# A change to a kernel

A Trainium2 kernel in raw Bass. Each change is traced through the code before it is run; then its result is given, and at the end why.

## The inputs

From the reference program:

~~~python
D_MODEL = 1024
BATCH = 1
SEQ = 512
DEPTH = 2
CHUNK = 64
D_MIX = D_MODEL
HEAD_DIM = 64
N_Q_HEADS = 8
N_KV_HEADS = 2
GQA_GROUP = N_Q_HEADS // N_KV_HEADS
D_ATTN = N_Q_HEADS * HEAD_DIM
D_KV = N_KV_HEADS * HEAD_DIM
WINDOW = 128
WINDOW_CHUNKS = WINDOW // CHUNK
ROPE_THETA = 10000.0
D_LRU = D_MIX - D_ATTN
LRU_BLOCKS = 8
LRU_BLOCK_DIM = D_LRU // LRU_BLOCKS
LRU_CONV_WIDTH = 4
LRU_C = 8.0
D_IN_PROJ = D_ATTN + 2 * D_KV + 2 * D_LRU
D_FF = 3 * D_MODEL
FFN_CONV_WIDTH = 3
N_MOD = 6
NORM_EPS = 1e-6
MASK_VALUE = -1e30
kernel_name = "hybrid_swa_sink_rglru_convffn_sandwich_adaln"
~~~

The reference program's inputs, by name, type and shape:

~~~text
x: float32 [1, 512, 1024]
c: float32 [1, 1024]
positions: int32 [1, 512]
ada_w: float32 [2, 1024, 6144]
ada_b: float32 [2, 6144]
mix_pre_g: float32 [2, 1024]
mix_post_g: float32 [2, 1024]
w_in: float32 [2, 1024, 1792]
attn_sinks: float32 [2, 8]
lru_conv_w: float32 [2, 4, 512]
lru_conv_b: float32 [2, 512]
lru_w_a: float32 [2, 8, 64, 64]
lru_b_a: float32 [2, 512]
lru_w_x: float32 [2, 8, 64, 64]
lru_b_x: float32 [2, 512]
lru_lambda: float32 [2, 512]
grp_g_attn: float32 [2, 512]
grp_g_lru: float32 [2, 512]
w_out: float32 [2, 1024, 1024]
ffn_pre_g: float32 [2, 1024]
ffn_post_g: float32 [2, 1024]
ffn_w_up: float32 [2, 1024, 6144]
ffn_conv_w: float32 [2, 3, 6144]
ffn_conv_b: float32 [2, 6144]
ffn_w_down: float32 [2, 3072, 1024]
~~~

## The kernel

This version passes the check below. Parts that the changes do not touch are left out, as marked.

~~~python
import numpy as np
import concourse.bass as bass
from concourse import mybir
from contextlib import ExitStack
P = 128
DEPTH, SEQ, D = 2, 512, 1024
CHUNK, HD, NQ, NKV = 64, 64, 8, 2
D_ATTN, D_LRU = 512, 512
DFF = 3072
EPS = 1e-6
MASK = -1e30
THETA = 10000.0
KT = D // P
AT, LT = D_ATTN // P, D_LRU // P
QT = SEQ // P
PAIRS = DFF // P
GROUPS = PAIRS // KT
PROJ = ["x"] * LT + ["k"] + ["q"] * AT + ["v"] + ["g"] * LT
NPROJ = len(PROJ)
NOUT = KT
GSTEP = 3 * KT
NCH = NPROJ + NOUT + GROUPS * GSTEP
NMOD = 6
CONVW = 4
FCONV = 3
SLOTS = [2 * (s % 4) + s // 4 for s in range(NQ)]
COLS = {}
# ... lines 28 to 34 left out
NPAR = _at
TWO_PI = 6.283185307179586
def _parts(value, bits, n):
    out = []
    for i in range(n):
        if i == n - 1:
            out.append(float(np.float32(value)))
        else:
            q = 2.0 ** (np.floor(np.log2(value)) - bits + 1)
            part = float(np.floor(value / q) * q)
            out.append(part)
            value -= part
    return out
PI_PARTS = _parts(TWO_PI, 11, 3)
ROUND_MAGIC = float(1.5 * 2 ** 23)
COARSE = 1024.0
class Tally:
    def __init__(self, sem):
        self.sem, self.n, self.marks = sem, 0, 0
    def mark(self, instruction):
        instruction.then_inc(self.sem, 1)
        self.n = self.n + 1
        self.marks += 1
GRP = 6
SLOTS_W = 6
PE_SHIFT = 4
SLAB = GRP * P
IN_GRP_BANKS = [0, 1, 2, 3, 4, 5]
UP_GRP_BANKS = [0, 1, 2, 3, 4, 6]
def build(nc, A):
    fp32, fp32r, i32 = mybir.dt.float32, mybir.dt.float32r, mybir.dt.int32
    ALU, ACT, AX = mybir.AluOpType, mybir.ActivationFunctionType, mybir.AxisListType
    ctx = ExitStack()
    with ctx:
        top = [(nc.sbuf_base + 31) // 32 * 32]
        def at(name, shape, offset, dt=fp32):
            return nc.alloc_sbuf_tensor_at("sb_" + name, shape, dt, offset=offset)
        def sb(name, shape, dt=fp32):
            here = top[0]
            size = 4
            for d in shape[1:]:
                size *= d
            top[0] = (here + size + 31) // 32 * 32
            return at(name, shape, here, dt)
        def sem(name):
            return ctx.enter_context(nc.semaphore(name))
# ... lines 81 to 84 left out
        I = sb("I", [P, 4, SEQ])
# ... lines 86 to 92 left out
        raw_at = top[0]
        raw = sb("raw", [P, SLOTS_W * KT * P])
        wL = at("wL", [P, SLOTS_W * KT * P], raw_at, fp32r)
        wH = sb("wH", [P, SLOTS_W * KT * P], fp32r)
        csb = sb("csb", [P, D])
        par = sb("par", [P, DEPTH, NPAR])
        mod = sb("mod", [P, DEPTH * NMOD, KT])
        fac = sb("fac", [P, DEPTH, 4, KT])
        gw = sb("gw", [P, 2 * LT, P])
        ones = sb("ones", [P, P])
        ident = sb("ident", [P, P])
        R = sb("R", [P, 4, SEQ])
# ... lines 105 to 113 left out
        tiny = sb("tiny", [P, 104])
        spl = sb("spl", [P, DEPTH, LT])
        nspl = sb("nspl", [P, DEPTH, LT])
        sp1 = sb("sp1", [P, DEPTH, LT])
        sp2 = sb("sp2", [P, DEPTH, LT])
        sp3 = sb("sp3", [P, DEPTH, LT])
        assert top[0] <= nc.sbuf_usable_end, top[0]
        ps = ctx.enter_context(nc.psum_tensor("ps", [P, 8 * SEQ], fp32))
        def bank(b, n=1):
            return ps[:, b * SEQ:(b + n) * SEQ]
        def xt(j):
            return x[:, j * SEQ:(j + 1) * SEQ]
        def yt(j):
            return y[:, j * SEQ:(j + 1) * SEQ]
        def rt(j):
            return R[:, j % 4, :]
        vwf = vw[:, :, :].rearrange("p a b -> p (a b)")
        vT = ssqv[:, :]
        Rf = R[:, :, :].rearrange("p a b -> p (a b)")
        scores = [work[:, :], Rf[:, 0:2 * SEQ]]
        probsT = [scr[:, :], Rf[:, 2 * SEQ:4 * SEQ]]
        sqb = [sq[:, :], work[:, SEQ:2 * SEQ]]
        xsqb = [sq[:, :], work[:, SEQ:2 * SEQ], work[:, 0:SEQ], ssq]
        presq = [scr[:, :], vwf, work[:, :], vwf]
        ada_slots = [adaw[:, 0, :], adaw[:, 1, :], vwf, scr[:, :]]
        def slot(n):
            return n % SLOTS_W
        def chunk_of(t, n):
            s = slot(n)
            return t[:, s * KT * P:(s + 1) * KT * P]
        def slab_of(t, kt):
            return t[:, kt * SLAB:(kt + 1) * SLAB]
        def block_of(t, n, kt):
            if n < GRP:
                return t[:, kt * SLAB + n * P:kt * SLAB + (n + 1) * P]
            return t[:, slot(n) * KT * P + kt * P:slot(n) * KT * P + (kt + 1) * P]
        def w_no(n):
            return n - GRP + 1
        def cols_bank(m):
            return bank(1 if m in (norm_no(0, 0), norm_no(1, 0)) else 7)
        def pcol(l, name, i=0):
            c = COLS[name] + i
            return par[:, l, c:c + 1]
        mx = [tiny[:, 0:8], tiny[:, 8:16]]
        den = [tiny[:, 16:24], tiny[:, 24:32]]
        es = [tiny[:, 32:40], tiny[:, 40:48]]
        eps = tiny[:, 56:57]
        sign = tiny[:, 57:58]
        freq = tiny[:, 58:59]
        sd8 = tiny[:, 48:56]
        rs8 = tiny[:, 88:96]
        csil = tiny[:, 64:72]
        craw = tiny[:, 72:80]
        ctmp = tiny[:, 80:88]
        gain1 = tiny[:, 96:104]
        w_in = [sem(f"w_in{i}") for i in range(SLOTS_W)]
        slab_in = [sem(f"slab_in{i}") for i in range(KT)]
        slab_hi, slab_lo, group_kt = sem("slab_hi"), sem("slab_lo"), sem("group_kt")
        w_hi, w_lo = sem("w_hi"), sem("w_lo")
        chunk_done = sem("chunk_done")
        stage_in = [sem(f"stage_in{i}") for i in range(2 * KT)]
        ada_in = [sem(f"ada_in{i}") for i in range(4)]
        ada_used = sem("ada_used")
        csil_ready, csil_mm, csb_ready = sem("csil_ready"), sem("csil_mm"), sem("csb_ready")
        shift_mm, shift_ready = sem("shift_mm"), sem("shift_ready")
        early_in, params_in, gw_in = sem("early_in"), sem("params_in"), sem("gw_in")
        x_in = [sem(f"x_in{i}") for i in range(4)]
        consts = sem("consts")
        dve_self, act_self = sem("dve_self"), sem("act_self")
        c_exp, sp_exp, sp_recip, sp_ready = sem("c_exp"), sem("sp_exp"), sem("sp_recip"), sem("sp_ready")
        presq_ready, presq_used, pool_self = sem("presq_ready"), sem("presq_used"), sem("pool_self")
        ang_ready, sin_ready, rope_ready = sem("ang_ready"), sem("sin_ready"), sem("rope_ready")
        ssq_ready, cols_ready, sd_ready = sem("ssq_ready"), sem("cols_ready"), sem("sd_ready")
        lru_summed = sem("lru_summed")
        rs_ready, rb_ready = sem("rs_ready"), sem("rb_ready")
        xsq_ready, xsq_used, sd_row, sd_cols = sem("xsq_ready"), sem("xsq_used"), sem("sd_row"), sem("sd_cols")
        xsum_ready, x_done2 = sem("xsum_ready"), sem("x_done2")
        sq_ready, sq_used = sem("sq_ready"), sem("sq_used")
# ... lines 192 to 209 left out
        NORMS = 5
        def norm_no(l, k):
            return 1 + l * NORMS + k
        X_NORMS = [norm_no(0, 2), norm_no(0, 4), norm_no(1, 2)]
        COL_NORMS = [m for m in range(norm_no(1, 3) + 1) if m not in X_NORMS]
        XSUM = 0
        X_DVE = [0, 2, 5, 7]
        X_POOL = [j for j in range(KT) if j not in X_DVE]
        def x_new(l, k, j):
            mine, s_ = (X_DVE, x_done2) if j in X_DVE else (X_POOL, x_done)
            return s_, (2 * l + k) * len(mine) + mine.index(j) + 1
        RB_BANK = [2, 4, 5, 6, 6]
        def conv_no(l, k):
            return KT + l * 3 * KT + k * KT
        LO_POOL = [1, 3, 5, 6]
        LO_DVE = [j for j in range(KT) if j not in LO_POOL]
        def lo_part(k0, j):
            mine, s_ = (LO_POOL, lo_ready2) if j in LO_POOL else (LO_DVE, lo_ready)
            return s_, k0 // KT * len(mine) + mine.index(j) + 1
        def biased_before(k0):
            k = k0 // KT
            return k - (k + 1) // 3 if k else 0
        def sq_no(l, k):
            return l * 2 * KT + k * KT
        def proj_release(l, i):
            dve_kinds = "xkq"
            if PROJ[i] in dve_kinds:
                per = sum(k in dve_kinds for k in PROJ)
                return acc_dve, l * per + sum(k in dve_kinds for k in PROJ[:i + 1])
            per = sum(k not in dve_kinds for k in PROJ)
            return acc_act, l * per + sum(k not in dve_kinds for k in PROJ[:i + 1])
        def in_bank(i):
            return IN_GRP_BANKS[i] if i < GRP else 6 + i % 2
        def gate_banks(j):
            return [(0, 1), (0, 1), (2, 3), (0, 1)][j]
        def up_bank(u):
            return UP_GRP_BANKS[u] if u < GRP else u % 4
        FIRST_G = NPROJ - LT
        FFN0 = NPROJ + NOUT
        def up_no(g, c):
            return FFN0 + g * GSTEP + c
        def down_no(g, j):
            return FFN0 + g * GSTEP + 2 * KT + j
        UNITS = {}
        _u = 2 * KT
        for _i in range(GRP, NPROJ):
            UNITS[_i] = [_u]
            _u += 1
        for _j in range(NOUT):
            UNITS[NPROJ + _j] = [_u, _u + 1]
            _u += 2
        for _g in range(GROUPS):
# ... lines 262 to 264 left out
            for _j in range(KT if _g < GROUPS - 1 else 0):
                UNITS[down_no(_g, _j)] = [_u, _u + 1]
                _u += 2
        assert _u == DEPTH * NMOD * KT, _u
        UNIT0 = 2 * KT - PE_SHIFT
        def unit_slot(u):
            return u % 2 if u < 3 * KT else u % 4
        def unit_fill(u):
            return sum(1 for v in range(2 * KT, u + 1) if unit_slot(v) == unit_slot(u))
        def unit_after(u):
            later = [v for v in range(u + 1, DEPTH * NMOD * KT) if unit_slot(v) == unit_slot(u)]
            return later[0] if later else None
        @block.sync
        def _(sp):
            sp.dma_start(craw, A["c"]).then_inc(early_in, 16)
            sp.dma_start(freq, A["inv_freq"]).then_inc(early_in, 16)
            sp.dma_start(sq[:, :].bitcast(i32), A["pos"]).then_inc(early_in, 16)
            part = KT * SEQ // 4
            for h in range(4):
                sp.dma_start(x[:, h * part:(h + 1) * part], A["x"][:, h * part:(h + 1) * part]).then_inc(x_in[h], 16)
            sp.dma_start(par[:, :, :], A["par"].rearrange("l p c -> p l c")).then_inc(params_in, 16)
            for kt in range(KT):
                sp.dma_start(stage[:, 2 * kt, :], A["ada"][KT + kt]).then_inc(stage_in[2 * kt], 16)
                sp.dma_start(stage[:, 2 * kt + 1, :], A["ada"][kt]).then_inc(stage_in[2 * kt + 1], 16)
                sp.dma_start(slab_of(raw, kt), A["w0"][kt]).then_inc(slab_in[kt], 16)
            sp.dma_start(gw[:, :, :], A["gw"][0]).then_inc(gw_in, 16)
            def refill(n):
                if n >= DEPTH * NCH:
                    return
                if n < 2 * GRP:
                    sp.wait_ge(*[(group_kt, 2), (group_kt, 3), (group_kt, 4), (group_kt, 6),
                                 (chunk_done, GRP), (chunk_done, GRP)][slot(n)])
                else:
                    sp.wait_ge(chunk_done, n - SLOTS_W + 1)
                sp.dma_start(chunk_of(raw, n), A["w"][n]).then_inc(w_in[slot(n)], 16)
            def ada_fill(u):
                sp.dma_start(ada_slots[unit_slot(u)], A["ada"][u]).then_inc(ada_in[unit_slot(u)], 16)
            for n in range(GRP, 2 * GRP):
                refill(n)
            sp.wait_ge(ada_used, UNIT0)
            ada_fill(2 * KT)
            ada_fill(2 * KT + 1)
            for l in range(DEPTH):
                for i in range(NCH):
                    if l == 0 and i < GRP:
                        continue
                    refill(l * NCH + i + SLOTS_W)
                    if l == 0 and i in UNITS:
                        for u in UNITS[i]:
                            nxt = unit_after(u)
                            if nxt is not None:
                                sp.wait_ge(ada_used, UNIT0 + u - 2 * KT + 1)
                                ada_fill(nxt)
                        if i == NPROJ - 1:
                            sp.wait_ge(o_mm, QT)
                            ada_fill(3 * KT + 2)
                            ada_fill(3 * KT + 3)
            for j in range(KT):
                sp.wait_ge(*x_new(DEPTH - 1, 1, j))
                sp.dma_start(A["out"][:, j * SEQ:(j + 1) * SEQ], xt(j)).then_inc(stored, 16)
            sp.wait_ge(stored, 16 * KT)
        @block.gpsimd
        def _(pool):
            made = 0
            def const(tile, value):
                nonlocal made
                nc.gpsimd.memset(tile, value).then_inc(consts, 1)
                made += 1
                pool.wait_ge(consts, made)
            const(ident[:, :], 0.0)
            const(ones[:, :], 1.0)
            const(eps, EPS)
            const(kd[:, :, 0:CHUNK], 0.0)
            for q4 in range(4):
                const(sign[32 * q4:32 * q4 + 32, :], -1.0 if q4 % 2 == 0 else 1.0)
            nc.gpsimd.affine_select(out=ident[:, :], in_=ident[:, :], compare_op=ALU.not_equal, fill=1.0,
                                    base=0, pattern=[[-1, P]], channel_multiplier=1).then_inc(consts, 1)
            GTT, GTS = nc.gpsimd.tensor_tensor, nc.gpsimd.tensor_scalar
            W = Tally(pool_self)
            def link(ins):
                W.mark(ins)
                pool.wait_ge(pool_self, W.n)
            pool.wait_ge(sin_ready, 2)
            link(GTS(sinT[:, :], sinT[:, :], sign, 0.0, ALU.mult, ALU.add))
            link(GTT(cosT[:, :], cosT[:, :], cosT[:, :], ALU.mult))
            GTS(cosT[:, :], cosT[:, :], -2.0, 1.0, ALU.mult, ALU.add).then_inc(rope_ready, 1)
            def lo_tiles(k0, dst, hi, biased, src):
                for j in LO_POOL:
                    if biased:
                        pool.wait_ge(pool_hi, biased_before(k0) * len(LO_POOL) + LO_POOL.index(j) + 1)
                    else:
                        pool.wait_ge(hi_ready, k0 + j + 1)
                    GTT(dst[:, j, :], src(j), hi[:, j, :].bitcast(fp32), ALU.subtract).then_inc(lo_ready2, 1)
            lo_tiles(0, hL, hH, True, rt)
            pool.wait_ge(sp_recip, 1)
            lam = par[:, :, COLS["lam"]:COLS["lam"] + LT]
            s1, s2, s3 = sp1[:, :, :], sp2[:, :, :], sp3[:, :, :]
            link(GTT(s2, s2, s1, ALU.mult))
            link(GTT(s1, s2, s2, ALU.mult))
            link(GTS(s3, s1, 1.0 / 17, 1.0 / 15, ALU.mult, ALU.add))
            for k in range(13, 0, -2):
                link(GTT(s3, s3, s1, ALU.mult))
                link(GTS(s3, s3, 1.0 / k, 1.0, ALU.add, ALU.mult))
            link(GTT(s3, s3, s2, ALU.mult))
            link(GTS(s1, lam, -0.5, 0.0, ALU.mult, ALU.max))
            link(GTT(s3, s3, s1, ALU.add))
            link(GTS(spl[:, :, :], s3, 8.0, 0.0, ALU.mult, ALU.add))
            GTS(nspl[:, :, :], s3, -16.0, 0.0, ALU.mult, ALU.add).then_inc(sp_ready, 1)
            def add_to_x(l, k):
                for j in X_POOL:
                    pool.wait_ge(y_scaled, (2 * l + k) * KT + j + 1)
                    GTT(xt(j), xt(j), yt(j), ALU.add).then_inc(x_done, 1)
            for l in range(DEPTH):
                for j in range(LT):
                    pool.wait_ge(sig_done, l * LT + j + 1)
                    GTT(I[:, j, :], I[:, j, :], xc[:, j, :], ALU.mult).then_inc(gated_ready, 1)
                pool.wait_ge(root_ready, l + 1)
                for j in range(LT):
                    pool.wait_ge(gated_ready, l * LT + j + 1)
                    GTT(I[:, j, :], I[:, j, :], R[:, j, :], ALU.mult).then_inc(drive_ready, 1)
                for t in range(QT - 1):
                    pool.wait_ge(den_ready, l * (QT - 1) + t + 1)
                    sc = scores[t % 2].rearrange("p (s k) -> p s k", s=NQ)
                    GTT(sc, sc, den[t % 2].unsqueeze(2).broadcast_to([P, NQ, P]), ALU.mult).then_inc(p_ready, 1)
                pool.wait_ge(scan_done, (l + 1) * LT)
                pool.wait_ge(gelu_ready, l + 1)
                for j in range(LT):
                    if j == LT - 1:
                        pool.wait_ge(*proj_release(l, NPROJ - 1))
                    GTT(yt(AT + j), yt(AT + j), xc[:, j, :], ALU.mult).then_inc(l_ready, 1)
                lo_tiles(conv_no(l, 0), mL, mH, False, yt)
                add_to_x(l, 0)
                lo_tiles(conv_no(l, 1), hL, hH, True, yt)
                add_to_x(l, 1)
                if l + 1 < DEPTH:
                    lo_tiles(conv_no(l, 2), hL, hH, True, yt)
        NCONST = 9
        @block.scalar
        def _(act):
            S = Tally(act_self)
            def self_wait():
                act.wait_ge(act_self, S.n)
            def split_step(n):
                if n >= DEPTH * NCH:
                    return
                act.wait_ge(w_in[slot(n)], n // SLOTS_W * 16)
                nc.scalar.activation(chunk_of(wH, n), chunk_of(raw, n), ACT.Copy).then_inc(w_hi, 1)
            def fetch_sqrt():
                nc.scalar.activation(tiny[:, 60:61], eps, ACT.Sqrt)
            def sd_step(m, dim, groups=1):
                act.wait_ge(cols_ready, COL_NORMS.index(m) + 1)
                nc.scalar.activation(sd8[:, 0:groups * QT], cols_bank(m)[:, 0:groups * QT], ACT.Sqrt, bias=eps,
                                     scale=1.0 / dim).then_inc(sd_ready, 1)
            def squares_of(m0, j, src, wait_sem, wait_value):
                act.wait_ge(wait_sem, wait_value)
                if j >= 2:
                    act.wait_ge(sq_used, m0 + j - 1)
                dst = ssq if j == 0 else sqb[j % 2]
                nc.scalar.activation(dst, src, ACT.Square).then_inc(sq_ready, 1)
            def x_norm(l, k):
                i = X_NORMS.index(norm_no(l, k + 1))
                for j in range(KT):
                    act.wait_ge(*x_new(l, k // 2, j))
                    if j >= 4:
                        act.wait_ge(xsq_used, i * (KT - 1) + j - 3)
                    nc.scalar.activation(xsqb[j % 4], xt(j), ACT.Square).then_inc(xsq_ready, 1)
                act.wait_ge(xsum_ready, i + 1)
                nc.scalar.activation(ssq[0:1, :], bank(XSUM)[0:1, :], ACT.Sqrt, bias=eps[0:1, :],
                                     scale=1.0 / D).then_inc(sd_row, 1)
            def hi_tile(k0, j, dst, bias, src):
                act.wait_ge(tmp_ready, k0 + j + 1)
                if bias is None:
                    nc.scalar.activation(dst[:, j, :], src(j), ACT.Copy).then_inc(hi_ready, 1)
                else:
                    nc.scalar.activation(dst[:, j, :], src(j), ACT.Identity,
                                         bias=bias[:, j:j + 1], scale=1.0).then_inc(hi_ready, 1)
                    if j in LO_POOL:
                        nc.scalar.activation(src(j), src(j), ACT.Identity,
                                             bias=bias[:, j:j + 1], scale=1.0).then_inc(pool_hi, 1)
            act.wait_ge(early_in, 48)
            nc.scalar.activation(ctmp, craw, ACT.Exp, scale=-1.0).then_inc(c_exp, 1)
            part = KT * SEQ // 4
            for h in range(4):
# ... lines 448 to 451 left out
                if h == 1:
                    act.wait_ge(csil_mm, 1)
                    nc.scalar.activation(csb[:, :], bank(4, 2), ACT.Copy).then_inc(csb_ready, 1)
            sd_step(0, D)
            act.wait_ge(params_in, 16)
            lam = par[:, :, COLS["lam"]:COLS["lam"] + LT]
            S.mark(nc.scalar.activation(sp1[:, :, :], lam, ACT.Abs))
            self_wait()
            nc.scalar.activation(sp2[:, :, :], sp1[:, :, :], ACT.Exp, scale=-1.0).then_inc(sp_exp, 1)
            act.wait_ge(ang_ready, 1)
            nc.scalar.activation(sinT[:, :], R[:, 0, :], ACT.Sin).then_inc(sin_ready, 1)
            nc.scalar.activation(cosT[:, :], R[:, 0, :], ACT.Sin, scale=0.5).then_inc(sin_ready, 1)
            for kt in range(KT):
                act.wait_ge(slab_in[kt], 16)
                nc.scalar.activation(slab_of(wH, kt), slab_of(raw, kt), ACT.Copy).then_inc(slab_hi, 1)
                act.wait_ge(shift_ready, kt + 1)
                hi_tile(0, kt, hH, mod[:, 0, :], rt)
            split_step(GRP)
            for l in range(DEPTH):
                B = l * NCH
                par_l = par[:, l, :]
                def gate_sigmoids(j):
                    act.wait_ge(gate_mm, l * LT + j + 1)
                    ba, bx = gate_banks(j)
                    S.mark(nc.scalar.activation(R[:, j, :], bank(ba), ACT.Sigmoid, bias=pcol(l, "ba", j)))
                    nc.scalar.activation(I[:, j, :], bank(bx), ACT.Sigmoid,
                                         bias=pcol(l, "bx", j)).then_inc(sig_done, 1)
                def decays(j):
                    self_wait()
                    S.mark(nc.scalar.activation(Adec[:, j, :], R[:, j, :], ACT.Exp,
                                                scale=nspl[:, l, j:j + 1]))
                    self_wait()
                    nc.scalar.activation(R[:, j, :], R[:, j, :], ACT.Tanh,
                                         scale=spl[:, l, j:j + 1]).then_inc(aT_ready, 1)
                def exps(t):
                    act.wait_ge(s_sub, l * QT + t + 1)
                    nc.scalar.activation(es[t % 2], es[t % 2], ACT.Exp)
                    nc.scalar.activation(scores[t % 2], scores[t % 2], ACT.Exp).then_inc(s_exp, 1)
                def copy_pt(t):
                    act.wait_ge(pt_mm, l * QT + t + 1)
                    if t >= 2:
                        act.wait_ge(o_mm, l * QT + t - 1)
                    nc.scalar.activation(probsT[t % 2], bank(4, 2), ACT.Copy).then_inc(pt_copied, 1)
                def copy_out(t):
                    act.wait_ge(o_mm, l * QT + t + 1)
                    o4 = bank(0).rearrange("p (j q) -> p j q", j=AT)
                    dst = y[:, 0:AT * SEQ].rearrange("p (j q) -> p j q", j=AT)[:, :, t * P:(t + 1) * P]
                    nc.scalar.activation(dst, o4, ACT.Copy)
                    if t >= 1:
                        act.wait_ge(osq_ready, l * QT + t)
                    nc.scalar.activation(sq[:, :], bank(0), ACT.Square).then_inc(o_copied, 1)
                for i, kind in enumerate(PROJ):
                    n = B + i
                    acc = bank(in_bank(i))
                    act.wait_ge(chunk_done, n + 1)
                    if kind == "x":
                        nc.scalar.activation(xc[:, i, :], acc, ACT.Identity, bias=pcol(l, "lcb", i),
                                             scale=pcol(l, "lcw", (CONVW - 1) * LT + i)).then_inc(x_base, 1)
                    elif kind in "kq":
                        if kind == "q":
                            act.wait_ge(*proj_release(l, i - 1))
                        for q4 in range(4):
                            o = q4 ^ 1
                            last = nc.scalar.activation(scr[32 * q4:32 * q4 + 32, 0:SEQ],
                                                        acc[32 * o:32 * o + 32, :], ACT.Copy)
                        last.then_inc(swap_ready, 1)
                    elif kind == "v":
                        act.wait_ge(v_pad, l + 1)
                        nc.scalar.activation(vT[:, CHUNK:], acc, ACT.Copy).then_inc(acc_act, 1)
                    else:
                        j = i - FIRST_G
                        act.wait_ge(gated_ready, l * LT + j + 1)
                        if j < LT - 1:
                            nc.scalar.activation(xc[:, j, :], acc, ACT.Copy).then_inc(acc_act, 1)
                        else:
                            nc.scalar.activation(xc[:, j, :], acc, ACT.Gelu_apprx_tanh).then_inc(acc_act, 1)
                    if i > 1 or (i == 1 and l > 0):
                        split_step(n + SLOTS_W - 1)
                    if GRP <= i < GRP + LT:
                        gate_sigmoids(i - GRP)
                    if l == 0 and i == GRP:
                        act.wait_ge(sp_ready, 1)
                    if GRP < i <= GRP + LT:
# ... lines 535 to 538 left out
                    if i == FIRST_G:
                        act.wait_ge(vw_mm, l + 1)
                        nc.scalar.activation(vwf, bank(4, 2), ACT.Copy).then_inc(vw_ready, 1)
                    if i == FIRST_G - 1:
                        exps(0)
# ... lines 544 to 561 left out
                for j in range(KT):
                    hi_tile(conv_no(l, 0), j, mH, None, yt)
                for j in range(NOUT):
                    n = B + NPROJ + j
                    act.wait_ge(chunk_done, n + 1)
                    if j == 0:
                        act.wait_ge(*lo_part(conv_no(l, 0), LO_DVE[-1]))
# ... lines 569 to 573 left out
                    nc.scalar.activation(dst, acc, ACT.Square).then_inc(sq_ready, 1)
                    nc.scalar.activation(yt(j), acc, ACT.Copy).then_inc(out_copied, 1)
                    split_step(n + SLOTS_W - 1)
                sd_step(norm_no(l, 1), D)
                split_step(B + FFN0 + GRP - 1)
                x_norm(l, 1)
                for j in range(KT):
                    hi_tile(conv_no(l, 1), j, hH, mod[:, l * NMOD + 3, :], yt)
                if l + 1 < DEPTH:
                    act.dma_start(gw[:, :, :], A["gw"][l + 1]).then_inc(gw_in, 16)
                for g in range(GROUPS):
                    for c in range(2 * KT):
# ... lines 586 to 589 left out
                        if c % 2:
                            act.wait_ge(f_taps, u)
                            nc.scalar.activation(I[:, p % 2, :], R[:, (c - 1) % 4, :],
                                                 ACT.Gelu_apprx_tanh).then_inc(f_gelu, 1)
                        act.wait_ge(chunk_done, n + 1)
                        col = g * KT + p + (c % 2) * PAIRS
                        nc.scalar.activation(
                            R[:, c % 4, :], bank(up_bank(g * 2 * KT + c)), ACT.Identity,
                            bias=par_l[:, COLS["fcb"] + col:COLS["fcb"] + col + 1],
                            scale=pcol(l, "fcw", 2 * 2 * PAIRS + col)).then_inc(f_base, 1)
                        if not (g == 0 and c == 0):
                            split_step(n + SLOTS_W - 1)
                        if c % 2:
                            act.wait_ge(f_mul, pr + 1)
                            nc.scalar.activation(mH[:, p, :], I[:, 2 + p % 2, :], ACT.Copy).then_inc(act_hi, 1)
                    if g == GROUPS - 1:
                        fetch_sqrt()
                    for j in range(KT):
                        if g == GROUPS - 1:
                            squares_of(sq_no(l, 1), j, yt(j), dn_read, l * KT * GROUPS + g * KT + j + 1)
                        split_step(B + down_no(g, j) + SLOTS_W - 1)
                sd_step(norm_no(l, 3), D)
                if l + 1 < DEPTH:
                    split_step(B + NCH + GRP - 1)
                    x_norm(l, 3)
                    for j in range(KT):
                        hi_tile(conv_no(l, 2), j, hH, mod[:, (l + 1) * NMOD, :], yt)
        @block.vector
        def _(dve):
            V = Tally(dve_self)
            TT, TS, STT = nc.vector.tensor_tensor, nc.vector.tensor_scalar, nc.vector.scalar_tensor_tensor
            def self_wait():
                dve.wait_ge(dve_self, V.n)
            def link(ins):
                V.mark(ins)
                self_wait()
            def lo_chunk(n):
                if n >= DEPTH * NCH:
                    return
                dve.wait_ge(w_hi, w_no(n))
                TT(chunk_of(wL, n), chunk_of(raw, n), chunk_of(wH, n).bitcast(fp32), ALU.subtract).then_inc(w_lo, 1)
            used = 0
            def dot_unit(tile, seg, kt):
                nonlocal used
                STT(out=tile, in0=tile, scalar=1.0, in1=csb[:, :], op0=ALU.mult, op1=ALU.mult,
                    accum_out=mod[:, seg, kt:kt + 1]).then_inc(ada_used, 1)
                used += 1
            def bias_col(seg, kt=0, n=KT):
                l, s = divmod(seg, NMOD)
                c = COLS["ada_b"] + s * KT + kt
                return par[:, l, c:c + n]
            def mod_unit(u):
                seg, kt = divmod(u, KT)
                dve.wait_ge(ada_in[unit_slot(u)], unit_fill(u) * 16)
                dot_unit(ada_slots[unit_slot(u)], seg, kt)
                if kt == KT - 1:
                    dve.wait_ge(ada_used, used)
                    link(TT(mod[:, seg, :], mod[:, seg, :], bias_col(seg), ALU.add))
            def factors(l, which):
                seg, gain = [(1, "mix_pre"), (2, "mix_post"), (4, "ffn_pre"), (5, "ffn_post")][which]
                g = par[:, l, COLS[gain]:COLS[gain] + KT]
                m = mod[:, l * NMOD + seg, :]
                if which % 2 == 0:
                    link(STT(out=fac[:, l, which, :], in0=m, scalar=1.0, in1=g, op0=ALU.add, op1=ALU.mult))
                else:
                    link(TT(fac[:, l, which, :], m, g, ALU.mult))
            def make_rs(m, groups=1):
                if m in X_NORMS:
                    dve.wait_ge(sd_cols, X_NORMS.index(m) + 1)
                    nc.vector.reciprocal(rs8[:, 0:QT], bank(7)[:, 0:QT]).then_inc(rs_ready, 1)
                else:
                    dve.wait_ge(sd_ready, COL_NORMS.index(m) + 1)
                    n = groups * QT
                    nc.vector.reciprocal(rs8[:, 0:n], sd8[:, 0:n]).then_inc(rs_ready, 1)
            def add_square(m0, j):
                dve.wait_ge(sq_ready, m0 + j + 1)
                if j > 0:
                    TT(ssq, ssq, sqb[j % 2], ALU.add).then_inc(sq_used, 1)
                else:
                    dve.sem_inc(sq_used, 1)
                dve.wait_ge(sq_used, m0 + j + 1)
                if j == KT - 1:
                    dve.sem_inc(ssq_ready, 1)
            def split_tiles(k0, src, gains, rbs, dst, bias, x_of=None):
                def tmp(j):
                    if x_of:
                        dve.wait_ge(*x_new(*x_of, j))
                    STT(out=yt(j), in0=src(j), scalar=gains(j), in1=rbs(j), op0=ALU.mult,
                        op1=ALU.mult).then_inc(tmp_ready, 1)
# ... lines 679 to 690 left out
            def hi_of(dst):
                return (hH if dst is hL else mH)[:, :, :].bitcast(fp32)
# ... lines 693 to 705 left out
            PI = 3.1415925
# ... lines 707 to 717 left out
            for kt in range(KT):
# ... lines 719 to 739 left out
                dve.wait_ge(slab_hi, kt + 1)
                TT(slab_of(wL, kt), slab_of(raw, kt), slab_of(wH, kt).bitcast(fp32), ALU.subtract).then_inc(slab_lo, 1)
                if kt not in LO_POOL:
                    dve.wait_ge(shift_ready, kt + 1)
# ... lines 744 to 750 left out
            for l in range(DEPTH):
                B = l * NCH
                par_l = par[:, l, :]
                def units(i):
                    if l == 0:
                        for u in UNITS.get(i, []):
                            mod_unit(u)
# ... lines 758 to 775 left out
                def normalise(t):
                    sc = scores[t % 2].rearrange("p (s k) -> p s k", s=NQ)
                    e8, d8 = es[t % 2], den[t % 2]
                    bc = lambda v: v.unsqueeze(2).broadcast_to([P, NQ, P])
                    dve.wait_ge(s_exp, l * QT + t + 1)
                    link(nc.vector.tensor_reduce(d8, sc, AX.X, ALU.add))
                    link(TT(d8, d8, e8, ALU.add))
                    if t < QT - 1:
                        nc.vector.reciprocal(d8, d8).then_inc(den_ready, 1)
                    else:
                        link(nc.vector.reciprocal(d8, d8))
                        TT(sc, sc, bc(d8), ALU.mult).then_inc(p_last, 1)
                def out_squares(t):
                    dve.wait_ge(o_copied, l * QT + t + 1)
                    nc.vector.tensor_reduce(ssq[:, t * P:(t + 1) * P],
                                            sq[:, :].rearrange("p (j q) -> p q j", j=AT),
                                            AX.X, ALU.add).then_inc(osq_ready, 1)
# ... lines 793 to 863 left out
                factors(l, 1)
                for j in range(NOUT):
                    n = B + NPROJ + j
                    add_square(sq_no(l, 0), j)
                    if j == NOUT - 1:
                        make_rs(norm_no(l, 1))
                    lo_chunk(n + SLOTS_W - 1)
                    units(NPROJ + j)
                def scale_y(which, k):
                    rb = bank(RB_BANK[k])
                    for j in range(KT):
                        STT(out=yt(j), in0=yt(j), scalar=fac[:, l, which, j:j + 1], in1=rb,
                            op0=ALU.mult, op1=ALU.mult).then_inc(y_scaled, 1)
                        if j in X_DVE:
                            dve.wait_ge(y_scaled, (2 * l + k // 2) * KT + j + 1)
                            TT(xt(j), xt(j), yt(j), ALU.add).then_inc(x_done2, 1)
                dve.wait_ge(rb_ready, norm_no(l, 1) + 1)
                dve.wait_ge(out_copied, (l + 1) * NOUT)
                scale_y(1, 1)
                lo_chunk(B + FFN0 + GRP - 1)
                factors(l, 2)
                make_rs(norm_no(l, 2))
# ... lines 886 to 888 left out
                for g in range(GROUPS):
                    for c in range(2 * KT):
# ... lines 891 to 902 left out
                        if c % 2:
                            dve.wait_ge(f_gelu, pr + 1)
                            dve.wait_ge(f_taps, u + 1)
                            TT(I[:, 2 + p % 2, :], I[:, p % 2, :], buf, ALU.mult).then_inc(f_mul, 1)
                        if not (g == 0 and c == 0):
                            lo_chunk(n + SLOTS_W - 1)
                        if c % 2:
                            dve.wait_ge(act_hi, pr + 1)
# ... lines 911 to 913 left out
                    for j in range(KT):
                        n = B + down_no(g, j)
                        dve.wait_ge(chunk_done, n + 1)
                        acc = bank(4 + j % 2)
                        if g == 0:
                            nc.vector.tensor_copy(yt(j), acc).then_inc(dn_read, 1)
                        else:
                            TT(yt(j), acc, yt(j), ALU.add).then_inc(dn_read, 1)
                        if g == GROUPS - 1:
                            add_square(sq_no(l, 1), j)
                        lo_chunk(n + SLOTS_W - 1)
                        units(down_no(g, j))
                factors(l, 3)
                make_rs(norm_no(l, 3))
                dve.wait_ge(rb_ready, norm_no(l, 3) + 1)
                scale_y(3, 3)
                if l + 1 < DEPTH:
                    lo_chunk(B + NCH + GRP - 1)
                    factors(l + 1, 0)
                    make_rs(norm_no(l, 4))
                    dve.wait_ge(rb_ready, norm_no(l, 4) + 1)
                    split_tiles(conv_no(l, 2), xt, lambda j: fac[:, l + 1, 0, j:j + 1],
                                lambda j: bank(RB_BANK[4]), hL, mod[:, (l + 1) * NMOD, :], (l, 1))
        @block.tensor
        def _(pe):
            def mm(out, a, b, start, stop, **kw):
                return nc.tensor.matmul(out, a, b, start=start, stop=stop, **kw)
            def tile_products(acc, n, hi_, lo_, ready=None):
                pe.wait_ge(w_lo, w_no(n))
                for kt in range(KT):
                    a, al = block_of(wH, n, kt), block_of(wL, n, kt)
                    if ready:
                        hi_sem, hi_value, lo_sem, lo_value = ready(kt)
                        pe.wait_ge(hi_sem, hi_value)
                        mm(acc, a, hi_[:, kt, :], kt == 0, False)
                        mm(acc, al, hi_[:, kt, :], False, False)
                        pe.wait_ge(lo_sem, lo_value)
                        last = mm(acc, a, lo_[:, kt, :], False, kt == KT - 1)
                        continue
                    mm(acc, a, hi_[:, kt, :], kt == 0, False)
                    mm(acc, a, lo_[:, kt, :], False, False)
                    last = mm(acc, al, hi_[:, kt, :], False, kt == KT - 1)
                last.then_inc(chunk_done, 1)
            def group_products(n0, banks, k0, between=None):
                slabs = n0 == 0
                for kt in range(KT - 2):
                    if slabs:
                        pe.wait_ge(slab_lo, kt + 1)
                    pe.wait_ge(hi_ready, k0 + kt + 1)
                    for c, b in enumerate(banks):
                        if kt == 0 and not slabs:
                            pe.wait_ge(w_lo, w_no(n0 + c))
                        mm(bank(b), block_of(wH, n0 + c, kt), hH[:, kt, :], kt == 0, False)
                        mm(bank(b), block_of(wL, n0 + c, kt), hH[:, kt, :], False, False)
                    if between:
                        between(kt)
                    pe.wait_ge(*lo_part(k0, kt))
                    for c, b in enumerate(banks):
                        last = mm(bank(b), block_of(wH, n0 + c, kt), hL[:, kt, :], False, False)
                    if slabs:
                        last.then_inc(group_kt, 1)
                for c, b in enumerate(banks):
                    for kt in range(KT - 2, KT):
                        if c == 0:
                            if slabs:
                                pe.wait_ge(slab_lo, kt + 1)
                            pe.wait_ge(hi_ready, k0 + kt + 1)
                        mm(bank(b), block_of(wH, n0 + c, kt), hH[:, kt, :], False, False)
                        mm(bank(b), block_of(wL, n0 + c, kt), hH[:, kt, :], False, False)
                        if c == 0:
                            pe.wait_ge(*lo_part(k0, kt))
                        last = mm(bank(b), block_of(wH, n0 + c, kt), hL[:, kt, :], False, kt == KT - 1)
                    last.then_inc(chunk_done, 1)
            def norm_cols(m, lru=None):
                def cols(g, src):
                    for t in range(QT):
                        last = mm(cols_bank(m)[:, g * QT + t:g * QT + t + 1], src[:, t * P:(t + 1) * P],
                                  ones[:, 0:1], True, True)
                    return last
                if lru is not None:
                    keep_clock(8, bank(1)[:, P:2 * P])
                    pe.wait_ge(lru_summed, lru + 1)
                    cols(1, I[:, 0, :])
                pe.wait_ge(ssq_ready, COL_NORMS.index(m) + 1)
                cols(0, ssq).then_inc(cols_ready, 1)
            def keep_clock(n, out):
                for _ in range(n):
                    mm(out, ident[:, :], ident[:, :], True, True)
            def x_sum(m):
                i = X_NORMS.index(m)
                keep_clock(8, bank(3)[:, 0:P])
                for j in range(KT):
                    pe.wait_ge(xsq_ready, i * KT + j + 1)
                    ins = mm(bank(XSUM), ones[:, :], xsqb[j % 4], j == 0, j == KT - 1)
                    ins.then_inc(xsq_used if j < KT - 1 else xsum_ready, 1)
                pe.wait_ge(sd_row, i + 1)
                for t in range(QT):
                    last = mm(bank(7)[:, t:t + 1], ssq[0:1, t * P:(t + 1) * P], ones[0:1, 0:1], True, True)
                last.then_inc(sd_cols, 1)
            def norm_spread(m, b, groups=1):
                pe.wait_ge(rs_ready, m + 1)
                for g in range(groups):
                    for t in range(QT):
                        last = mm(bank(b + g)[:, t * P:(t + 1) * P],
                                  rs8[:, g * QT + t:g * QT + t + 1].broadcast_to([P, P]), ident[:, :], True, True)
                last.then_inc(rb_ready, 1)
            def shift_sums(kt):
                pe.wait_ge(stage_in[2 * kt + 1], 16)
                for k in range(KT):
                    last = mm(bank(7)[:, 8 + kt:9 + kt], stage[:, 2 * kt + 1, k * P:(k + 1) * P], csil[:, k:k + 1],
                              k == 0, k == KT - 1)
                last.then_inc(shift_mm, 1)
            pe.wait_ge(consts, NCONST)
            pe.wait_ge(csil_ready, 1)
            for kt in range(KT):
                last = mm(bank(4, 2)[:, kt * P:(kt + 1) * P], csil[:, kt:kt + 1].broadcast_to([P, P]), ident[:, :],
                          True, True)
            last.then_inc(csil_mm, 1)
            norm_cols(0)
# ... lines 1033 to 1035 left out
            for l in range(DEPTH):
                B = l * NCH
                def gates(j):
                    ba, bx = gate_banks(j)
                    if j == 0:
                        pe.wait_ge(gw_in, 16 * (l + 1))
                        pe.wait_ge(*proj_release(l, 1))
                    elif j == 2:
                        pe.wait_ge(*proj_release(l, 3))
                    else:
                        pe.wait_ge(*proj_release(l, j))
                        pe.wait_ge(sig_done, l * LT + (j + 1) // 2)
                    mm(bank(ba), gw[:, j, :], xc[:, j, :], True, True)
                    mm(bank(bx), gw[:, LT + j, :], xc[:, j, :], True, True).then_inc(gate_mm, 1)
                def values():
                    pe.wait_ge(*proj_release(l, FIRST_G - 1))
                    pe.wait_ge(*proj_release(l, GRP - 1))
                    for w in range(SEQ // CHUNK):
                        last = nc.tensor.transpose(bank(4, 2)[:, w * P:(w + 1) * P],
                                                   vT[:, w * CHUNK:w * CHUNK + P], ident[:, :])
                    last.then_inc(vw_mm, 1)
                def scores_mm(t):
# ... lines 1058 to 1062 left out
                    for s in range(NQ):
                        h = SLOTS[s]
                        at_ = HD * (h % 2)
                        for half in range(2):
                            w = (2 * t + half) * CHUNK
                            last = mm(bank(2, 2)[half * CHUNK:(half + 1) * CHUNK, s * P:(s + 1) * P],
                                      yt(h // 2)[at_:at_ + HD, w:w + CHUNK],
                                      kd[at_:at_ + HD, h // (NQ // NKV), w:w + P], True, True)
                    last.then_inc(s_mm, 1)
                def probs_transposed(t):
# ... lines 1073 to 1104 left out
                def shifts_between(kt):
                    if l == 0 and kt + 1 < PE_SHIFT:
                        shift_sums(kt + 1)
# ... lines 1108 to 1137 left out
                for j in range(NOUT):
                    n = B + NPROJ + j
                    if j >= 2:
                        pe.wait_ge(out_copied, l * NOUT + j - 1)
                    k0 = conv_no(l, 0)
                    ready = (lambda kt: (hi_ready, k0 + kt + 1, *lo_part(k0, kt))) if j == 0 else None
# ... lines 1144 to 1168 left out
def columns(a):
    a = np.asarray(a)
    return np.swapaxes(a.reshape(*a.shape[:-1], a.shape[-1] // P, P), -1, -2)
def kernel(**inputs):
# ... lines 1173 to 1175 left out
    L = DEPTH
    def tiles(w, n_k):
        w = w.reshape(n_k, P, w.shape[1] // P, P)
        return w.transpose(2, 1, 0, 3)
# ... lines 1180 to 1183 left out
        w_in = tiles(a["w_in"][l], KT)
# ... lines 1185 to 1214 left out
    def put(name, cols):
        par[:, :, COLS[name]:COLS[name] + cols.shape[-1]] = cols
# ... lines 1217 to 1226 left out
    arrays = {
# ... lines 1228 to 1231 left out
        "in_inv_freq": np.tile(inv, P // half).reshape(P, 1),
    }
    nc = bacc.Bacc("TRN2", target_bir_lowering=False, num_devices=1)
    A = {}
    for name, arr in arrays.items():
        A[name[3:]] = nc.dram_tensor(name, arr.shape, mybir.dt.from_np(arr.dtype), kind="ExternalInput").ap()
    A["out"] = nc.dram_tensor("out_0", (P, KT * SEQ), mybir.dt.float32, kind="ExternalOutput").ap()
# ... lines 1239 to 1243 left out
~~~

## The check

Each version is built for the chip and then run in the instruction-level simulator with its race detector on. The run must end, and the outputs must be finite and agree with the reference within bounds. A version can fail by a data race, a semaphore race, a deadlock, NaN or inf, wrong values, a read of memory that it has not written, or a refusal by the build. The simulator fills memory that was never written with NaN and refuses most reads of bytes that still belong to an earlier tile. The race detector takes semaphore waits and drains, with what follows from them, as order. Queue order serves between TensorE's matmuls and transposes, except in the row-tile case below; on another engine it does not order a compute instruction's write after an earlier compute instruction's read, whatever the distance. It also counts as data races, when nothing orders them, two engines on one PSUM bank and 32-partition quadrant, reads included; two matmuls from different row tiles of one tiling mode into one bank and quadrant; and two Pool instructions in which different Q7 cores both read or both write the same 16 partitions, the cores being counted from each operand's start partition. A wait on an engine's compute instruction covers its earlier compute instructions. Most reads of SBUF or PSUM bytes last written under another tensor's name are refused, padding included.

## Change 1, to the kernel above

~~~diff
--- before.py
+++ after.py
@@ -147,8 +147,16 @@
             if n < GRP:
                 return t[:, kt * SLAB + n * P:kt * SLAB + (n + 1) * P]
             return t[:, slot(n) * KT * P + kt * P:slot(n) * KT * P + (kt + 1) * P]
+        def by_dma(n):
+            return n >= 2 * GRP and n % NCH < FFN0
         def w_no(n):
             return n - GRP + 1
+        def lo_no(n):
+            return sum(not by_dma(m) for m in range(GRP, n + 1))
+        def add_no(n):
+            return sum(by_dma(m) and slot(m) == slot(n) for m in range(n + 1)) * 16
+        def plain_no(n):
+            return sum(not by_dma(m) and m >= GRP and slot(m) == slot(n) for m in range(n + 1)) * 16
         def cols_bank(m):
             return bank(1 if m in (norm_no(0, 0), norm_no(1, 0)) else 7)
         def pcol(l, name, i=0):
@@ -167,6 +175,8 @@
         ctmp = tiny[:, 80:88]
         gain1 = tiny[:, 96:104]
         w_in = [sem(f"w_in{i}") for i in range(SLOTS_W)]
+        w_cast = [sem(f"w_cast{i}") for i in range(SLOTS_W)]
+        w_add = [sem(f"w_add{i}") for i in range(SLOTS_W)]
         slab_in = [sem(f"slab_in{i}") for i in range(KT)]
         slab_hi, slab_lo, group_kt = sem("slab_hi"), sem("slab_lo"), sem("group_kt")
         w_hi, w_lo = sem("w_hi"), sem("w_lo")
@@ -289,7 +299,7 @@
                 sp.dma_start(slab_of(raw, kt), A["w0"][kt]).then_inc(slab_in[kt], 16)
             sp.dma_start(gw[:, :, :], A["gw"][0]).then_inc(gw_in, 16)
             def refill(n):
-                if n >= DEPTH * NCH:
+                if n >= DEPTH * NCH or by_dma(n):
                     return
                 if n < 2 * GRP:
                     sp.wait_ge(*[(group_kt, 2), (group_kt, 3), (group_kt, 4), (group_kt, 6),
@@ -370,19 +380,34 @@
             link(GTT(s3, s3, s1, ALU.add))
             link(GTS(spl[:, :, :], s3, 8.0, 0.0, ALU.mult, ALU.add))
             GTS(nspl[:, :, :], s3, -16.0, 0.0, ALU.mult, ALU.add).then_inc(sp_ready, 1)
+            def weights(m, cast=True):
+                n = m + SLOTS_W - 1
+                if cast and n < DEPTH * NCH and by_dma(n):
+                    pool.wait_ge(chunk_done, n - SLOTS_W + 1)
+                    nc.gpsimd.dma_start(chunk_of(wH, n), A["w"][n]).then_inc(w_cast[slot(n)], 16)
+                n = m + SLOTS_W - 2
+                if n < DEPTH * NCH and by_dma(n) and (n % NCH != GRP - 1 or not cast):
+                    pool.wait_ge(w_hi, w_no(n))
+                    nc.gpsimd.dma_start(chunk_of(wL, n), A["w"][n], accum_op=ALU.add).then_inc(w_add[slot(n)], 16)
             def add_to_x(l, k):
                 for j in X_POOL:
                     pool.wait_ge(y_scaled, (2 * l + k) * KT + j + 1)
                     GTT(xt(j), xt(j), yt(j), ALU.add).then_inc(x_done, 1)
             for l in range(DEPTH):
+                B = l * NCH
+                for i in range(1 if l else GRP, GRP):
+                    weights(B + i)
                 for j in range(LT):
+                    weights(B + GRP + j)
                     pool.wait_ge(sig_done, l * LT + j + 1)
                     GTT(I[:, j, :], I[:, j, :], xc[:, j, :], ALU.mult).then_inc(gated_ready, 1)
+                weights(B + GRP + LT)
                 pool.wait_ge(root_ready, l + 1)
                 for j in range(LT):
                     pool.wait_ge(gated_ready, l * LT + j + 1)
                     GTT(I[:, j, :], I[:, j, :], R[:, j, :], ALU.mult).then_inc(drive_ready, 1)
                 for t in range(QT - 1):
+                    weights(B + GRP + LT + 1 + t)
                     pool.wait_ge(den_ready, l * (QT - 1) + t + 1)
                     sc = scores[t % 2].rearrange("p (s k) -> p s k", s=NQ)
                     GTT(sc, sc, den[t % 2].unsqueeze(2).broadcast_to([P, NQ, P]), ALU.mult).then_inc(p_ready, 1)
@@ -393,10 +418,16 @@
                         pool.wait_ge(*proj_release(l, NPROJ - 1))
                     GTT(yt(AT + j), yt(AT + j), xc[:, j, :], ALU.mult).then_inc(l_ready, 1)
                 lo_tiles(conv_no(l, 0), mL, mH, False, yt)
+                for j in range(NOUT):
+                    weights(B + NPROJ + j)
                 add_to_x(l, 0)
                 lo_tiles(conv_no(l, 1), hL, hH, True, yt)
+                for i in range(GRP):
+                    weights(B + NCH - GRP + i)
                 add_to_x(l, 1)
                 if l + 1 < DEPTH:
+                    weights(B + NCH)
+                    weights(B + NCH + 1, False)
                     lo_tiles(conv_no(l, 2), hL, hH, True, yt)
         NCONST = 9
         @block.scalar
@@ -407,7 +438,12 @@
             def split_step(n):
                 if n >= DEPTH * NCH:
                     return
-                act.wait_ge(w_in[slot(n)], n // SLOTS_W * 16)
+                if by_dma(n):
+                    act.wait_ge(w_cast[slot(n)], add_no(n))
+                    nc.scalar.activation(chunk_of(wL, n), chunk_of(wH, n).bitcast(fp32), ACT.Copy,
+                                         scale=-1.0).then_inc(w_hi, 1)
+                    return
+                act.wait_ge(w_in[slot(n)], plain_no(n))
                 nc.scalar.activation(chunk_of(wH, n), chunk_of(raw, n), ACT.Copy).then_inc(w_hi, 1)
             def fetch_sqrt():
                 nc.scalar.activation(tiny[:, 60:61], eps, ACT.Sqrt)
@@ -624,7 +660,7 @@
                 V.mark(ins)
                 self_wait()
             def lo_chunk(n):
-                if n >= DEPTH * NCH:
+                if n >= DEPTH * NCH or by_dma(n):
                     return
                 dve.wait_ge(w_hi, w_no(n))
                 TT(chunk_of(wL, n), chunk_of(raw, n), chunk_of(wH, n).bitcast(fp32), ALU.subtract).then_inc(w_lo, 1)
@@ -938,8 +974,13 @@
         def _(pe):
             def mm(out, a, b, start, stop, **kw):
                 return nc.tensor.matmul(out, a, b, start=start, stop=stop, **kw)
+            def weights_ready(n):
+                if by_dma(n):
+                    pe.wait_ge(w_add[slot(n)], add_no(n))
+                else:
+                    pe.wait_ge(w_lo, lo_no(n))
             def tile_products(acc, n, hi_, lo_, ready=None):
-                pe.wait_ge(w_lo, w_no(n))
+                weights_ready(n)
                 for kt in range(KT):
                     a, al = block_of(wH, n, kt), block_of(wL, n, kt)
                     if ready:
@@ -962,7 +1003,7 @@
                     pe.wait_ge(hi_ready, k0 + kt + 1)
                     for c, b in enumerate(banks):
                         if kt == 0 and not slabs:
-                            pe.wait_ge(w_lo, w_no(n0 + c))
+                            weights_ready(n0 + c)
                         mm(bank(b), block_of(wH, n0 + c, kt), hH[:, kt, :], kt == 0, False)
                         mm(bank(b), block_of(wL, n0 + c, kt), hH[:, kt, :], False, False)
                     if between:
~~~

### Trace

1. The hunks in order.
- Helpers `by_dma`, `lo_no`, `add_no`, `plain_no`: pure counting over chunk numbers.
- Semaphores `w_cast[6]` and `w_add[6]`: twelve new ones.
- SP `refill`: skips `by_dma` chunks, so `raw` and `w_in` get fewer fills.
- Pool `weights(m, cast)`: a DMA into `wH` (n = m+5) and an accumulating DMA into `wL` (n = m+4), with calls spread over the Pool stream.
- ACT `split_step`: for these chunks, waits `w_cast`, writes `wL = -wH`, increments `w_hi`; the plain path waits `plain_no`.
- DVE `lo_chunk`: skips them, so `w_lo` rises less.
- PE `weights_ready`: waits `w_add` or the renumbered `w_lo`.

2. Constants: NPROJ = 4+1+4+1+4 = 14, NOUT = 8, GSTEP = 24, GROUPS = 3, NCH = 94, FFN0 = 22. `by_dma` holds for n = 12..21 and 94..115.

3. Is each such chunk cast once and added once, in order? Layer 0: `range(GRP, GRP)` is empty. m = 6..9 casts 12, 13, 14 and adds 12, 13. m = 10 casts 15, adds 14. m = 11..13 casts 16..18, adds 15..17. m = 14..21 casts 19..21, adds 18..21. m = 88..93 casts 94..98, adds 94..97. m = 94 casts 99, adds 98. `weights(95, False)` adds 99. Layer 1 starts at m = 95: casts 100, and its add of 99 is skipped because 99 % 94 = 5 = GRP-1 with cast true. m = 96..99 casts 101..104, adds 100..103. m = 100..107 casts 105..112, adds 104..111. m = 108..115 casts 113..115, adds 112..115. The set is complete, with no repeats.

4. Semaphore values. `add_no(12)` = 16 and `add_no(18)` = 32 in slot 0; chunk 96, also slot 0, gives 48. The issue order matches. `plain_no(22)` in slot 4 counts chunks 10 and 22, so 32, and SP fills exactly those by then. `w_hi` still rises once per chunk, so `w_no` holds. `w_lo` rises only for plain chunks, which is `lo_no`. Each slot has only one cast and one add in flight, since the next cast in the slot waits for `chunk_done`. Full increments of 16 are awaited, as the Trainium skill asks for a DMA. No semaphore race appears.

5. Reuse of `wH`. `pool.wait_ge(chunk_done, n - SLOTS_W + 1)`: for n = 12 that is 7, so chunk 6 of slot 0 is finished, and the slab chunks 0..5 before it. The older DVE and ACT readers of that slot are ordered behind PE's `w_lo` or `w_add` wait. The cast cannot overwrite a live operand.

6. Does `wL` suffer from sharing its offset with `raw`? For chunk 12 ACT writes all 1024 columns of the slot as `wL`, and the accumulating DMA reads `wL` only after `pool.wait_ge(w_hi, w_no(n))`. The bytes were last written under the same name, so there is no stale-name read. ACT's write follows `w_cast`, which follows `chunk_done`, so PE's reads of the old `wL` are over. When `raw` returns for n = 22, SP waits `chunk_done` 17, and PE reached that only after `w_add` of 16. ACT then reads `raw` written as `raw`. Closed.

7. Is the arithmetic right? hi is `w` cast to fp32r, `wL` starts as -hi, and the DMA adds `w`: w - hi, as the DVE subtraction gave. Both DMAs are on GpSimd; the Trainium skill, in its DMA page, makes cast and accumulate SWDGE-only and says that a float32r destination always casts, so the first DMA is a defined cast. The second both casts and accumulates; the skill does not say that the pair is barred, nor whether the sum or the source is rounded first. If the source were rounded first, `wL` would come out near zero and precision would drop. This remains a residual risk for F or H.

8. The same page warns that an accumulate reads its destination and writes it later, so other accesses to those bytes must wait. ACT's write is awaited through `w_hi`, and PE waits the full `w_add`. Nothing else touches the slot between. Each destination element is named once.

9. Deadlock, layer 0 projections. At i = 7 ACT's `split_step(12)` needs the cast in `weights(7)`, which on Pool follows `sig_done` 1; ACT gave that at i = 6. At i = 8, chunk 13 needs `sig_done` 2, given at i = 7 after its split. At i = 9, chunk 14 needs `sig_done` 3, given at i = 8. At i = 10, chunk 15 needs `sig_done` 4, given at i = 9. Adds of 12, 13 and 14 wait `w_hi` 7, 8, 9, from i = 7, 8, 9. PE reaches chunk 12 with its add already issuable.

10. At i = 11 `split_step(16)` needs `weights(11)`, which follows `root_ready`; i = 12 needs `den_ready` 1 (from `exps(0)` at i = 9 and `normalise(0)`); i = 13 needs `den_ready` 2, hence an `exps(1)` before ACT's split at i = 13. The lines that place the root and `exps(1)` on ACT are left out. This is a new backward dependence of ACT on Pool and a place where a cycle could sit; no printed line shows one.

11. Output chunks. ACT at j = 0 waits `chunk_done` 15 and then splits 19; Pool, past `lo_tiles`, casts 19 on `chunk_done` 14 and adds 18 on `w_hi` 13, given at i = 13. j = 1 and 2 follow alike. The last add, 21, waits for the split at j = 2, which does not wait on Pool's later work. `add_to_x` comes after, and nothing before it needs x.

12. Layer boundary. Down chunk 89 (j = 3) splits 94, whose cast waits `chunk_done` 89. Chunk 99's cast sits behind `add_to_x(0, 1)`, which needs `y_scaled`; that needs norm 3's `sd_ready`, and `sd_step(norm_no(l, 3), D)` stands before `split_step(B + NCH + GRP - 1)`. The add of 99 waits for that split and precedes `lo_tiles`. PE's group at 94 then finds all six adds. The early add of 99 is needed here: left to m = 95, it would follow a cast waiting on chunk 94 itself.

13. Layer 1: at m = 95 the cast of 100 waits `chunk_done` 95, and ACT splits 100 at i = 1. At m = 99, cast 104 waits `chunk_done` 99 and ACT splits it at i = 5. m = 100 precedes the `sig_done` wait and needs `chunk_done` 100, met by the group alone. The last, add 115, waits the split at j = 2 in the out loop. No cycle.

14. Weighing: coverage, counts, names and slot reuse close. The riskiest new access is the accumulating DMA into `wL`, closed for order by `pool.wait_ge(w_hi, w_no(n))` and `pe.wait_ge(w_add[slot(n)], add_no(n))`. What remains is the rounding of the cast-accumulate and the hidden root and `exps(1)` placement. The forecast is a pass, with moderate confidence.

Verdict before the run: it passes the check (chance of passing: 62 in 100).

### Result

The version passed the check. It also gave the right result on a Trainium2 chip.

## Why change 1 passed

A near version deadlocked:

~~~text
DeadlockException: Deadlock detected!
simulate(): machine quiescent with 32 timeline(s) still parked — deadlock:
  core 0 I-1051: parked on SemWait { wait: SyncWait { sync_type: semaphore, id: 106, ant_name: Some("w_cast0"), wait_mode: sem_ge_imm, wait_value: Some(16), wait_reg: None }, receive_overhead_ns: 8 }
  core 0 I-139: parked on SemWait { wait: SyncWait { sync_type: semaphore, id: 152, ant_name: Some("ada_used"), wait_mode: sem_ge_imm, wait_value: Some(14), wait_reg: None }, receive_overhead_ns: 0 }
[cut]
~~~

From that version to this one:

~~~diff
--- before.py
+++ after.py
@@ -381,11 +381,11 @@
             link(GTS(spl[:, :, :], s3, 8.0, 0.0, ALU.mult, ALU.add))
             GTS(nspl[:, :, :], s3, -16.0, 0.0, ALU.mult, ALU.add).then_inc(sp_ready, 1)
-            def weights(m):
+            def weights(m, cast=True):
                 n = m + SLOTS_W - 1
-                if n < DEPTH * NCH and by_dma(n):
+                if cast and n < DEPTH * NCH and by_dma(n):
                     pool.wait_ge(chunk_done, n - SLOTS_W + 1)
                     nc.gpsimd.dma_start(chunk_of(wH, n), A["w"][n]).then_inc(w_cast[slot(n)], 16)
                 n = m + SLOTS_W - 2
-                if n < DEPTH * NCH and by_dma(n):
+                if n < DEPTH * NCH and by_dma(n) and (n % NCH != GRP - 1 or not cast):
                     pool.wait_ge(w_hi, w_no(n))
                     nc.gpsimd.dma_start(chunk_of(wL, n), A["w"][n], accum_op=ALU.add).then_inc(w_add[slot(n)], 16)
@@ -399,17 +399,17 @@
                     weights(B + i)
                 for j in range(LT):
+                    weights(B + GRP + j)
                     pool.wait_ge(sig_done, l * LT + j + 1)
                     GTT(I[:, j, :], I[:, j, :], xc[:, j, :], ALU.mult).then_inc(gated_ready, 1)
-                    weights(B + GRP + j)
+                weights(B + GRP + LT)
                 pool.wait_ge(root_ready, l + 1)
                 for j in range(LT):
                     pool.wait_ge(gated_ready, l * LT + j + 1)
                     GTT(I[:, j, :], I[:, j, :], R[:, j, :], ALU.mult).then_inc(drive_ready, 1)
-                weights(B + GRP + LT)
                 for t in range(QT - 1):
+                    weights(B + GRP + LT + 1 + t)
                     pool.wait_ge(den_ready, l * (QT - 1) + t + 1)
                     sc = scores[t % 2].rearrange("p (s k) -> p s k", s=NQ)
                     GTT(sc, sc, den[t % 2].unsqueeze(2).broadcast_to([P, NQ, P]), ALU.mult).then_inc(p_ready, 1)
-                    weights(B + GRP + LT + 1 + t)
                 pool.wait_ge(scan_done, (l + 1) * LT)
                 pool.wait_ge(gelu_ready, l + 1)
@@ -428,4 +428,5 @@
                 if l + 1 < DEPTH:
                     weights(B + NCH)
+                    weights(B + NCH + 1, False)
                     lo_tiles(conv_no(l, 2), hL, hH, True, yt)
         NCONST = 9
~~~

The easiest break is the new dependence of ACT on Pool. ACT's `split_step(12)` runs at i = 7, since `split_step(n + SLOTS_W - 1)` adds 5, and waits `w_cast0` for `add_no(12)` = 16. In the loop it stands before `gate_sigmoids(i - GRP)`, which at i = 7 is the second increment of `sig_done`.

In the near version Pool called `weights(B + GRP + j)` after `pool.wait_ge(sig_done, l * LT + j + 1)`. The cast of chunk 12 is in `weights(7)`, so at j = 1 it waited for `sig_done` 2 while ACT waited for the cast. I-1051, parked on `w_cast0` at 16, is that ACT wait: only `split_step` waits on `w_cast`. I-139, on `ada_used` at 14, fits SP waiting for unit 17 (12 + 17 - 16 + 1) at i = 7; it is likely a consequence, as the DVE lines between are left out.

Here `weights(B + GRP + j)` stands before the wait, so the cast of 12 needs only `sig_done` 1, given at i = 6. The same shift puts `weights(B + GRP + LT)` before `root_ready` and the next call before each `den_ready`. The rule comes from the code and the message: Pool and ACT each issue in order, and a wait blocks all that follows it.

The trace in hindsight. Step 9 decided it: it placed the cast of chunk 12 after `sig_done` 1 and ACT's grant at i = 6; in the near version it stood after `sig_done` 2, the cycle that the message reports. Its later pairs, chunks 13, 14 and 15 on `sig_done` 2, 3 and 4, recount correctly, as do 16, 32 and 48 in slot 0.

Step 10 rested on left-out lines for `root_ready` and `exps(1)`; the pass settles that no cycle sits there. Step 7 left open whether a casting, accumulating DMA is accepted and keeps enough precision; the build and check settle it for the simulator, and the separate chip run settles it for this kernel on trn2.

To carry over. When a load moves to a compute engine's queue, check for each chunk that no wait ahead of the issue depends on an instruction which the consumer engine issues only after waiting for that load.
